# A change to a kernel

A Trainium2 kernel in raw Bass. Each change is traced through the code before it is run; then its result is given, and at the end why.

## The inputs

From the reference program:

~~~python
D_MODEL = 1024
BATCH = 1
SEQ = 256
DEPTH = 2
D_MIX = D_MODEL
SSD_INNER = D_MODEL // 2
SSD_HEAD_DIM = 64
SSD_HEADS = SSD_INNER // SSD_HEAD_DIM
SSD_GROUPS = 2
SSD_HEADS_PER_GROUP = SSD_HEADS // SSD_GROUPS
SSD_STATE = 64
SSD_CONV = 4
SSD_CHUNK = 128
SSD_CONV_DIM = SSD_INNER + 2 * SSD_GROUPS * SSD_STATE
DT_MIN = 0.001
DT_MAX = 0.1
MLA_HEADS = 4
MLA_Q_RANK = D_MODEL // 4
MLA_KV_RANK = D_MODEL // 8
MLA_NOPE = 64
MLA_ROPE = 32
MLA_V = 64
MLA_OUT = MLA_HEADS * MLA_V
MLA_SCALE = (MLA_NOPE + MLA_ROPE) ** -0.5
MLA_Q_BLOCK = 128
ROPE_THETA = 10000.0
GM_GROUPS = 4
GM_GROUP_DIM = 64
GM_WIDTH = GM_GROUPS * GM_GROUP_DIM
GM_CHUNK = 128
IN_SIZES = (SSD_INNER, SSD_INNER, SSD_GROUPS * SSD_STATE, SSD_GROUPS * SSD_STATE, SSD_HEADS,
            MLA_Q_RANK, MLA_KV_RANK, MLA_ROPE, GM_WIDTH, GM_WIDTH)
D_IN = sum(IN_SIZES)
D_FF = 2816
N_EXPERTS = 8
TOP_K = 2
DN_ALPHA = (2 * DEPTH) ** 0.25
DN_BETA = (8 * DEPTH) ** -0.25
LN_EPS = 1e-5
RMS_EPS = 1e-6
def setup_inputs(seed=0):
    out = dict(first_inputs(seed))
    for name, value in second_inputs(seed + 1).items():
        if name != "x":
            out[name + "_2"] = value
    return out
def setup_inputs(seed=0):
    import zlib
    import numpy as np
    out = dict(_drawn_inputs(seed))
    spreads = {}
    factors = {'ssd_conv_b': 3.813,
     'ssd_d': 4.956,
     'ssd_norm_w': 4.964,
     'mla_q_norm': 8.0,
     'mla_kv_norm': 8.0,
     'gm_ln_g': 8.0,
     'gm_ln_b': 8.0,
     'b_mod_2': 3.017,
     'norm_mix_2': 8.0,
     'moba_q_norm_2': 8.0,
     'moba_k_norm_2': 8.0,
     'moba_out_norm_2': 8.0,
     'diff_q_norm_2': 8.0,
     'diff_k_norm_2': 8.0,
     'diff_lambda_2': 4.617,
     'diff_subln_2': 8.0,
     'norm_ffn_2': 7.094}
    for name, (base, spread) in spreads.items():
        noise = np.random.default_rng([zlib.crc32(name.encode()), seed]).standard_normal(out[name].shape)
        drawn = base * np.exp(spread * noise) if base else spread * noise
        out[name] = __import__('jax').numpy.asarray(drawn.astype(out[name].dtype))
    for name, factor in factors.items():
        out[name] = (out[name] * factor).astype(out[name].dtype)
    return out
~~~

## The kernel

This version passes the check below. Parts that the changes do not touch are left out, as marked.

~~~python
from contextlib import ExitStack, nullcontext
import concourse.bass as bass
from concourse import mybir
# ... lines 4 to 10 stand in the diff
ALPHA = (2 * 2) ** 0.25
LAM_INIT = [0.2, 0.35550906759096926]
# ... lines 13 to 18 left out
C_ID, C_TRI, C_MASK, C_SM, C_IOTA, C_ROPE, C_INV, C_ONE = 0, 128, 256, 640, 768, 896, 960, 968
C_ALL = 1096
# ... lines 21 to 28 left out
    def last(self):
        return self.sem, self.n
class Counting:
    def wait_ge(self, sem, value):
        return self
    def then_inc(self, sem, by):
        return self
# ... lines 36 to 54 left out
        before, self.held[b] = self.held[b], key
        self.of_key[key] = self.tiles[b]
        return self.tiles[b], before
    def of(self, *key):
        return self.of_key.get(key, self.tiles[0])
def hybrid_kernel(nc, a, out):
    ctx = ExitStack()
    with ctx:
        def sb(name, shape, dt=F32):
            return ctx.enter_context(nc.sbuf_tensor(name, shape, dt))
# ... lines 65 to 67 left out
        def spaced(at=AT):
# ... lines 69 to 82 left out
        hA, hl = sb_over("hA", [128, 8, 256], "hl")
        hh = sb("hh", [128, 8, 256], F32R)
        spaced()
        XN, xl = sb_over("XN", [128, 2, 1024], "xl")
        YT, yl = sb_over("YT", [128, 8, 256], "yl")
        PT, PTr = sb_over("PT", [128, 4304], "PTr")
        YK = sb("YK", [128, 2, 1024])
        spaced()
        at_qk = (nc.sbuf_base + 31) // 32 * 32
        QK = sb("QK", [128, 4, 4, 256])
# ... lines 93 to 96 left out
        cols = sb("cols", [128, 8, 16])
        cst = sb("cst", [128, C_ALL])
# ... lines 99 to 102 left out
        both = sb("both", [128, 16])
        warm = sb("warm", [128, 1])
        csil = sb("csil", [128, 16])
        small = sb("small", [128, 2, 24])
# ... lines 107 to 123 left out
        st = sb("st", [128, 256])
        pos = sb("pos", [128, 2], I32)
# ... lines 126 to 131 stand in the diff
        flag = sb("flag", [128, 1], I32)
        sstat = sb("sstat", [128, 96])
        lam = sb("lam", [128, 2])
        le = sb("le", [128, 4])
        bank = [ctx.enter_context(nc.psum_tensor(f"bank{i}", [128, 512], F32)) for i in range(8)]
        Y = [bank[0:2], bank[2:4]]
        R = Banks(bank[4:8])
        R2 = Banks(bank[1:4])
        ident = cst[:, C_ID:C_ID + 128]
# ... lines 141 to 144 left out
        iota = cst[:, C_IOTA:C_IOTA + 128]
        rope1 = cst[:, C_ROPE:C_ROPE + 64].rearrange("p (t c) -> p t c", t=2)
        inv2 = cst[:, C_INV:C_INV + 8]
        ones = cst[:, C_ONE:C_ONE + 128]
        zc = PT[:, 0:1024].rearrange("p (t c) -> p t c", t=2)
        P1 = PT[:, 1024:2896].rearrange("p (t c) -> p t c", t=2)
        QKf = QK[:, :, :, :].rearrange("p a b c -> p (a b c)")
# ... lines 152 to 188 left out
        yh, ylo = PTr[:, 1536:2560], PTr[:, 2560:3584]
# ... lines 190 to 200 stand in the diff
            return [e for e in (2 * p - 1, 2 * p) if 0 <= e < 8]
        lg, eq, ix, o1, o2 = (sstat[:, 16 * i:16 * i + 16].rearrange("p (t c) -> p t c", t=2) for i in range(5))
        picked, posm = (st2[:, 16 * i:16 * i + 16].rearrange("p (t c) -> p t c", t=2) for i in range(2))
        rv1, rv2, ri1 = (sstat[:, 80 + 2 * i:82 + 2 * i] for i in range(3))
        columns, column = {}, [0]
        def stat(n, *name):
            if name not in columns:
                if column[0] + n > 256:
                    column[0] = 0
                columns[name] = st[:, column[0]:column[0] + n]
                column[0] += n
            return columns[name]
        def bc(v, shape):
            return v.to_broadcast(shape)
# ... lines 215 to 233 left out
        def krows(w):
            return w.rearrange("(k p) c -> p k c", p=128)
# ... lines 236 to 268 left out
        def weave(main, extra, lead=2, tail=1):
# ... lines 270 to 303 left out
                             mods((5, 2), (6, 0), (6, 1), (6, 2), (7, 0), (7, 1), (7, 2)) if l == 0 else []))
# ... lines 305 to 311 stand in the diff
               ("wout2", 0, 1), ("ffn2", 0, "w2", 10), ("wout2", 1, 1), ("ffn2", 1, "w2", 10)]
        sums = {}
# ... lines 314 to 344 left out
        main, many, few = Signals("main"), Signals("many"), Signals("few")
        s_acc, s_pool, s_drain = signal("acc"), signal("pool"), [signal("drain_" + e) for e in ("pe", "act", "dve")]
        s_ring = [signal(f"ring{i}", 16) for i in range(NS)]
        s_c2, s_cst, s_x, s_pa, s_pb, s_pd, s_sm, s_ang = (signal(n, 16) for n in ("c2", "cst", "x", "pa", "pb", "pd", "sm", "ang"))
# ... lines 349 to 354 left out
        def at(*name):
            if counting[0]:
                return main.act.sem, 0
            return when[name]
# ... lines 359 to 386 left out
        def tensor_program(pe):
            R.start()
            def psum(*key):
                ps, before = R.take(key)
                if before is not None:
                    pe.wait_ge(*at("free", *before))
                return ps
# ... lines 394 to 406 left out
            def busy(n, *free, ps=None):
                ps = ps or Y[0][0]
# ... lines 409 to 415 stand in the diff
                R.of_key["sum", m, j] = ps
# ... lines 417 to 447 left out
            def together(m):
                ps = psum("together", m)
                for j in range(2):
                    pe.wait_ge(*at("acc", m, j))
                    for i in range(8):
                        x = pe.matmul(ps[:, 8 * j + i:8 * j + i + 128], sums_at(m, j)[0][:, 128 * i:128 * i + 128], ones, start=True, stop=True)
                x.then_inc(*main.small(("sum", m, 0), ("sum", m, 1)))
            def summed(place):
                for m, j in sums.get(place, []):
# ... lines 457 to 459 left out
                    if j < 2:
# ... lines 461 to 464 left out
                        x.then_inc(*main.small(("sum", m, j)))
                    else:
                        pe.wait_ge(*at("acc", m, j))
                        for h in range(2):
# ... lines 469 to 475 stand in the diff
                        pe.wait_ge(*at(*name))
                    for kk in steps:
                        if t and kk == 2 and second_half:
                            pe.wait_ge(*at(*second_half))
                        if t == 0:
                            ban[kk] = psum(*key, kk)
                        for i in range(2):
# ... lines 483 to 489 stand in the diff
                    pe.wait_ge(*at("y", name, l, i))
# ... lines 491 to 637 left out
            def mixer1(l, m):
# ... lines 639 to 797 left out
                gate_block(1)
# ... lines 799 to 810 stand in the diff
                differences(1)
# ... lines 812 to 835 left out
            def mixer2(l, m):
# ... lines 837 to 920 left out
                to_features((*M, "yT"), YK, [[(*M, "moba", 0)]] * 2, (0,))
# ... lines 922 to 939 stand in the diff
                pe.matmul(ps[:, 0:8], tri, picked[:, 0, :], start=True, stop=True)
                for c, first in ((8, tri), (16, ones)):
                    pe.matmul(ps[:, c:c + 8], first, picked[:, 1, :], start=True, stop=False)
                    x = pe.matmul(ps[:, c:c + 8], ones, picked[:, 0, :], start=False, stop=True)
                x.then_inc(*main.small(("places",)))
# ... lines 945 to 950 stand in the diff
                    for t in range(2):
# ... lines 952 to 957 stand in the diff
                s = few
                def gather(p, q):
# ... lines 960 to 979 left out
                def turn(G):
                    ps = psum("u", G)
                    pe.wait_ge(*at("few", "u", G))
                    for c in range(2 * len(results_of(G % 6))):
                        x = pe.transpose(ps[:, 128 * c:128 * c + 128], U[:, 128 * c:128 * c + 128], ident)
                    x.then_inc(*s.turn(("few", "u turned", G)))
                def up(G, n):
                    e, g = divmod(G, 6)
                    ps, steps, c = psum("up", G, n), 8 // len(halves_of(g)), 256 * len(results_of(g))
                    for k in halves_of(g):
# ... lines 990 to 997 stand in the diff
                            if kc == 3 and n == "w1" and G:
                                turn(G - 1)
# ... lines 1000 to 1072 left out
            together(2)
            to_features(("h", 2), XN, [[("xn", 2, 0)], [("xn", 2, 1, 0)]], second_half=("xn", 2, 1, 1))
# ... lines 1075 to 1083 stand in the diff
            pe.wait_ge(*at("flag"))
            n = pe.value_load(flag[0:1, 0:1], min_val=0, max_val=256)
            state = R.i, list(R.held)
            with pe.If(n > 128):
# ... lines 1088 to 1139 left out
        def scalar_program(act):
# ... lines 1141 to 1158 left out
            def summed(place):
                for m, j in sums.get(place, []):
                    if j == 2:
                        for h in range(2):
                            act.wait_ge(*at("gatesum", m, h))
                            if h == 0 and m >= NG:
                                act.wait_ge(*at("r", m - NG, 1, 1))
                            ps = R2.of("gatesum", 0, h) if m == 0 else R.of("gatesum", m, h)
                            act.activation(gate[m % NG][:, 512 * h:512 * h + 512], ps[:, :], ACT.Identity, bias=(ones[:, 0:1] if m < 4 else 0.0)).then_inc(
                                *main.act(("gate", m, h), ("free", "gatesum", m, h)))
            def roots_next():
                if "roots" in roots:
                    act.wait_ge(*roots["roots"])
                act.activation(warm[:, :], ones[:, 0:1], ACT.Sqrt).then_inc(*main.act())
                roots["roots"] = main.act.last()
            def together(m):
                if m in TOGETHER:
                    act.wait_ge(*at("sum", m, 1))
                    act.activation(both[:, :], R.of("together", m)[:, 0:16], ACT.Copy).then_inc(*main.act(("sums", m), ("free", "together", m)))
            def layer_norm(i):
                roots_next()
                for t in range(2):
                    mv = stat(4, "ln", i)[:, 2 * t:2 * t + 2]
# ... lines 1182 to 1187 left out
            def rms_rows(m, ready):
                roots_next()
                ss = stat(4, "rms", m)
                for t in range(2):
                    for h in range(2):
                        c, v = slice(512 * h, 512 * h + 512), ss[:, 2 * t + h:2 * t + h + 1]
                        act.wait_ge(*at(*ready(t, h)))
                        act.activation(XN[:, t, c], X[:, t, c], ACT.Square, accum_out=v).then_inc(*main.act())
                        act.wait_ge(*main.act.last())
                        if h == 0:
                            act.activation(v, v, ACT.Identity, bias=eps[:, 1:2], scale=1.0 / 1024).then_inc(*main.act())
                        else:
                            act.wait_ge(*main.act.last())
                            act.activation(v, v, ACT.Sqrt, bias=ss[:, 2 * t:2 * t + 1], scale=1.0 / 1024).then_inc(*main.act(("rms", m, t, "sd")))
                    if t == 0:
# ... lines 1203 to 1209 stand in the diff
                        act.wait_ge(*at("cols", m, 1))
                    ps = R.of("h", m, odd)
# ... lines 1212 to 1221 stand in the diff
                        act.wait_ge(*at(*M, "yT", "turned", kk))
                        ps = R.of(*M, "yT", kk)
# ... lines 1224 to 1228 left out
                    else:
                        act.wait_ge(*at(*M, "yT", 2 * kk + 1))
# ... lines 1231 to 1287 left out
            def mixer1(l, m):
# ... lines 1289 to 1400 left out
                def scale(kc):
# ... lines 1402 to 1410 left out
                latents()
# ... lines 1412 to 1417 stand in the diff
                    feature_gates(c0)
# ... lines 1419 to 1451 left out
            def mixer2(l, m):
# ... lines 1453 to 1550 left out
                mixed(M, range(1), scale)
                sd((*M, "moba", 1), stat(8, *M, "moba ss", 1))
# ... lines 1553 to 1570 stand in the diff
                def rows_of(p, q, es):
                    ps = R.of("gather", p, q)
                    act.wait_ge(*at("few", "gathered", p, q))
# ... lines 1574 to 1597 left out
                def turn(G):
                    c = 256 * len(results_of(G % 6))
                    act.wait_ge(*at("few", "u turned", G))
                    if G >= 2:
                        act.wait_ge(*at("few", "down", G - 2))
                    act.activation(uhf[:, 512 * (G % 2):512 * (G % 2) + c], R.of("u", G)[:, 0:c], ACT.Copy).then_inc(*s.act(("few", "uh", G)))
# ... lines 1604 to 1647 left out
            def rows(tile, landed, r0, src):
                act.dma_start(tile[r0:r0 + src.shape[0], 0:src.shape[1]], src).then_inc(*landed)
# ... lines 1650 to 1672 left out
            act.wait_ge(*at("lambda sums"))
# ... lines 1674 to 1680 left out
            layer_norm(2)
# ... lines 1682 to 1694 stand in the diff
            with act.If(n > 128):
# ... lines 1696 to 1717 left out
        def vector_program(dve):
# ... lines 1719 to 1721 left out
            def settled():
                dve.wait_ge(*vec.last())
# ... lines 1724 to 1741 left out
                    dve.tensor_copy(cols[:, 0, 0:8], ps).then_inc(*vec(("cols", 0, 0)))
# ... lines 1743 to 1746 left out
                dve.scalar_tensor_tensor(cols[:, 0, 8:16], ps, 1.0, pD[:, 0:8], ALU.add, ALU.mult).then_inc(*vec(("cols", 0, 1)))
# ... lines 1748 to 1759 left out
            def together(m):
                for j in range(2):
                    while ("mod", m, j, 3) in mods_left:
                        gemv(mods_left.pop(0))
                dve.wait_ge(*at("sums", m))
                for j in range(2):
                    columns_of(m, j, both[:, 8 * j:8 * j + 8])
# ... lines 1767 to 1796 left out
                dve.tensor_scalar(ss, ss, 1.0 / n, eps, ALU.mult, ALU.add).then_inc(*vec((*name, "var")))
                dve.wait_ge(*at(*name, "sd"))
                dve.reciprocal(ss, ss).then_inc(*vec())
            def statistics(i, t, h, src, ready):
                dve.wait_ge(*at(*ready))
                dve.bn_stats(stat(12, "ln bs", i, t)[:, 6 * h:6 * h + 6], src[:, t, 512 * h:512 * h + 512]).then_inc(*vec())
            def spread(i, t):
                mv = stat(4, "ln", i).rearrange("p (t c) -> p t c", t=2)
                settled()
                dve.bn_aggr(mv[:, t, :], stat(12, "ln bs", i, t)).then_inc(*vec(("ln", i, t, "var")))
            def root_of(i, t):
                mv = stat(4, "ln", i).rearrange("p (t c) -> p t c", t=2)
# ... lines 1809 to 1812 left out
            def offset(i):
                mv = root_of(i, 0)
                dve.scalar_tensor_tensor(stat(1, "ln offset", i), mv[:, 0, 0:1], -1.0, mv[:, 0, 1:2], ALU.mult, ALU.mult).then_inc(*vec(("ln", i, 0, "offset")))
            def normalized(i, t, src):
                mv = root_of(i, t)
# ... lines 1818 to 1821 left out
            def layer_rows(i, rows, tiles=range(2), s=main):
                dve.wait_ge(*at("ln rows", i))
                for t in tiles:
                    dve.wait_ge(*at("xn", i, t))
                    dve.tensor_tensor(X[:, t, :], XN[:, t, :], rows[:, 0, :], ALU.mult).then_inc(*s.vec())
                    dve.wait_ge(*s.vec.last())
                    dve.tensor_tensor(X[:, t, :], X[:, t, :], rows[:, 1, :], ALU.add).then_inc(*s.vec(("x", i, t)))
            def root(m, t):
                v = stat(4, "rms", m)[:, 2 * t + 1:2 * t + 2]
                dve.wait_ge(*at("rms", m, t, "sd"))
                dve.reciprocal(v, v).then_inc(*vec(("rms", m, t, "root")))
                return v
            def scaled(m):
                v = root(m, 1)
                settled()
# ... lines 1837 to 1843 stand in the diff
                    ps = R.of("h", m, kk)
# ... lines 1845 to 1855 stand in the diff
                        dve.wait_ge(*at(*M, "yT", "turned", kk))
                        ps = R.of(*M, "yT", kk)
                        for i in range(2):
                            x = evac(YT[:, 2 * kk + i, :], ps[:, 256 * i:256 * i + 256])
                            x.then_inc(*vec((*M, "yT", 2 * kk + i), ("free", *M, "yT", kk)))
                    z = slice(2 * kk, 2 * kk + 2)
                    dve.wait_ge(*at(*M, "yh", kk))
                    dve.tensor_tensor(yl[:, z, :], YT[:, z, :], hh[:, z, :].bitcast(F32), ALU.subtract).then_inc(*vec(("y", name, l, kk)))
            def residual(m, t, h, y_of, ready, s=main):
# ... lines 1865 to 1875 left out
            def boundary(m, y_of, ready):
                for t in range(2):
                    for h in range(2):
                        residual(m, t, h, y_of, ready)
                        statistics(m + 1, t, h, XN, ("r", m, t, h))
                        if t == 1 and h == 0:
                            offset(m + 1)
                    spread(m + 1, t)
                normalized(m + 1, 1, XN)
# ... lines 1885 to 1988 left out
            def mixer1(l, m):
# ... lines 1990 to 2160 left out
                def late_features():
# ... lines 2162 to 2164 left out
                    x.then_inc(*vec(("y", "wout", l, 2), ("free", *M, "yT", 2)))
# ... lines 2166 to 2170 left out
                layer_rows(m, rows1, (1,))
# ... lines 2172 to 2181 stand in the diff
                block("win", 1792)
# ... lines 2183 to 2238 left out
                    def b8(v):
                        return bc(v.unsqueeze(2), [128, 2, 8, 8])
# ... lines 2241 to 2320 left out
            def router():
                def b8(v):
                    return bc(v.unsqueeze(2), [128, 2, 8])
                io = bc(iota8.unsqueeze(1), [128, 2, 8])
                def top(vm, oh):
                    settled()
                    dve.tensor_reduce(vm, lg, AXX, ALU.max).then_inc(*vec())
                    settled()
                    dve.tensor_tensor(eq, lg, b8(vm), ALU.not_equal).then_inc(*vec())
                    settled()
                    dve.scalar_tensor_tensor(ix, eq, 64.0, io, ALU.mult, ALU.add).then_inc(*vec())
                    settled()
# ... lines 2333 to 2362 stand in the diff
                dve.reciprocal(rv1, rv1).then_inc(*vec())
                settled()
                dve.tensor_tensor(rv2, rv2, rv1, ALU.mult).then_inc(*vec())
                settled()
                dve.tensor_tensor(o1, o1, b8(rv1), ALU.mult)
                dve.tensor_tensor(o2, o2, b8(rv2), ALU.mult).then_inc(*vec())
                settled()
# ... lines 2370 to 2386 stand in the diff
                        residual(3, t, h, lambda t, h: YK[:, t, 512 * h:512 * h + 512], lambda t, h: [("many", 7, "kept", t, h)], many)
            def moe_picked():
                s = few
                def places(p):
                    if p >= 2:
                        dve.wait_ge(*at("few", "gathered", p - 2, 1 if p == 2 else 3))
                    for e in experts_of(p):
                        if p >= 2 and e > 3:
                            dve.wait_ge(*at("few", "S turned", e - 4))
                        for t in range(2):
                            x = dve.tensor_scalar(ga_S[:, p % 2, t, pair_of(e)[1], :], iota, posm[:, t, e:e + 1], None, ALU.is_equal)
                    x.then_inc(*s.vec(("few", "S", p)))
                def rows_of(p, q, es):
                    dve.wait_ge(*at("few", "gathered", p, q))
# ... lines 2401 to 2411 left out
                    dve.tensor_tensor(hgl[e % 3][:, z, :], hg[e % 3][:, z, :], hgh[e % 3][:, z, :].bitcast(F32), ALU.subtract).then_inc(*s.vec(("few", "hg", e, "low", half)))
# ... lines 2413 to 2416 left out
                        dve.tensor_tensor(ylo[:, z], Y[e % 2][h][:, :], yh[:, z].bitcast(F32), ALU.subtract).then_inc(*s.vec(("few", "y", e, h)))
                def turn(G):
                    c = 256 * len(results_of(G % 6))
                    z = slice(512 * (G % 2), 512 * (G % 2) + c)
                    dve.wait_ge(*at("few", "uh", G))
                    dve.tensor_tensor(ulf[:, z], R.of("u", G)[:, 0:c], uhf[:, z].bitcast(F32), ALU.subtract).then_inc(
                        *s.vec(("few", "uT", G), ("free", "u", G)))
                def group(G):
# ... lines 2425 to 2432 left out
                        low_rows(e + 1, 0)
# ... lines 2434 to 2441 stand in the diff
                        dve.wait_ge(*at("few", "xh"))
                        dve.wait_ge(*at("few", "gathered", 0, 1))
                        dve.tensor_tensor(xl[:, :, :], XN[:, :, :], xh.bitcast(F32), ALU.subtract).then_inc(*s.vec(("few", "xl")))
                    low_halves(s, feeds(s, ("moe", e, "w3", g, 0)))
                    low_halves(s, feeds(s, ("moe", e, "w3", g, halves_of(g)[-1])))
                    dve.wait_ge(*at("few", "silu", G))
# ... lines 2448 to 2523 left out
            boundary(1, sums_in, lambda t, h: [("main", "ffn", 0, "result", t, h)])
            together(2)
# ... lines 2526 to 2539 stand in the diff
                moe_all()
# ... lines 2541 to 2580 left out
        def gpsimd_program(pool):
# ... lines 2582 to 2652 left out
            def lambdas():
                pool.wait_ge(*at("lambda exp"))
                for l in range(2):
                    pool.tensor_tensor(lam[:, l:l + 1], le[:, 2 * l + 1:2 * l + 2], le[:, 2 * l:2 * l + 1], ALU.subtract).then_inc(*s_pool())
                    pool.wait_ge(*s_pool.last())
                    pool.tensor_scalar(lam[:, l:l + 1], lam[:, l:l + 1], -LAM_INIT[l], None, ALU.add).then_inc(*s_pool(("lambda", l)))
            def after_mixer1(l):
# ... lines 2660 to 2662 left out
                pool.wait_ge(*at("Y", "wout", l, 1, 1))
                ln_rows(2 * l + 2, YTr if l else rows1, a["post_ln_g"][l, 1], a["post_ln_b"][l, 1])
# ... lines 2665 to 2670 stand in the diff
            for l in range(2):
# ... lines 2672 to 2675 left out
            for l in range(2):
                row(small[:, l, 0:8], a["ssd_dt_bias"][l], s_sm())
                row(small[:, l, 8:16], a["ssd_a_log"][l], s_sm())
# ... lines 2679 to 2685 stand in the diff
            edges(0)
# ... lines 2687 to 2697 left out
            bias(2, 0, 1, 2)
# ... lines 2699 to 2704 stand in the diff
            bias(6, 0, 1, 2)
            bias(7, 0, 1, 2)
        def sync_program(sp):
            def load(s, n):
                key, parts = plan[n]
# ... lines 2710 to 2722 left out
            def rows(tile, landed, r0, src):
                sp.dma_start(tile[r0:r0 + src.shape[0], 0:src.shape[1]], src).then_inc(*landed)
# ... lines 2725 to 2819 left out
~~~

## The check

Each version is built for the chip and then run in the instruction-level simulator with its race detector on. The run must end, and the outputs must be finite and agree with the reference within bounds. A version can fail by a data race, a semaphore race, a deadlock, NaN or inf, wrong values, a read of memory that it has not written, or a refusal by the build. The simulator fills memory that was never written with NaN and refuses most reads of bytes that still belong to an earlier tile. The race detector takes semaphore waits and drains, with what follows from them, as order. Queue order serves between TensorE's matmuls and transposes, except in the row-tile case below; on another engine it does not order a compute instruction's write after an earlier compute instruction's read, whatever the distance. It also counts as data races, when nothing orders them, two engines on one PSUM bank and 32-partition quadrant, reads included; two matmuls from different row tiles of one tiling mode into one bank and quadrant; and two Pool instructions in which different Q7 cores both read or both write the same 16 partitions, the cores being counted from each operand's start partition. A wait on an engine's compute instruction covers its earlier compute instructions. Most reads of SBUF or PSUM bytes last written under another tensor's name are refused, padding included.

## Change 1, to the kernel above

~~~diff
--- before.py
+++ after.py
@@ -4,7 +4,6 @@
 F32 = mybir.dt.float32
 I32 = mybir.dt.int32
 F32R = mybir.dt.float32r
-KEEP, WIDE = mybir.dt.bfloat16, 256
 ALU = mybir.AluOpType
 ACT = mybir.ActivationFunctionType
 AXX = mybir.AxisListType.X
@@ -126,6 +125,9 @@
         rp2 = sb("rp2", [128, 2, 2, 8])
         mlaw = sb("mlaw", [128, 1280])
         rtr = sb("rtr", [128, 8, 8])
+        rtm = sb("rtm", [128, 2, 8, 8])
+        rsum = sb("rsum", [128, 16])
+        rall = sb("rall", [128, 16])
         eps = sb("eps", [128, 2])
         comb = sb("comb", [128, 2, 8])
         st2 = sb("st2", [128, 48])
@@ -190,11 +192,11 @@
         U = PT[:, 3584:4096]
         hAf, hlf = (v[:, :, :].rearrange("p k c -> p (k c)") for v in (hA, hl))
         hT = QKf[:, 2048:4096].rearrange("p (k c) -> p k c", k=8)
+        rT = QKf[:, 2048:4096].rearrange("p (t k c) -> p t k c", t=2, k=8)
         hg = [QKf[:, 1024 * j:1024 * j + 1024].rearrange("p (k s) -> p k s", k=8) for j in range(2)] + [hAf[:, 1024:2048].rearrange("p (k s) -> p k s", k=8)]
         hgl = [hgl2[:, j] for j in range(2)] + [hlf[:, 1024:2048].rearrange("p (k s) -> p k s", k=8)]
         hgh = [hgh2[:, j] for j in range(2)] + [hlf[:, 0:1024].rearrange("p (k s) -> p k s", k=8)]
         xh = hh[:, :, :].rearrange("p (t k) c -> p t (k c)", t=2)
-        lgT = PT[0:8, 3584:3840]
         def pair_of(e):
             return (e + 1) // 2, (e + 1) % 2
         def experts_of(p):
@@ -305,7 +307,7 @@
         split = [key for key, _ in plan if key[0] != "mod" and key not in WHOLE]
         turn_of = {key: i for i, key in enumerate(split)}
         moe0, moe1 = turn_of["moe", 0, "w1", 0, 0], turn_of["moe", 7, "w2", 10]
-        EARLY = 2
+        EARLY = 3
         STAGE = [("win", 0, 1536), ("ffn", 0, "w1", 0, 1), ("win", 1, 1536), ("moe", 0, "w1", 0, 0),
                  ("win2", 0, 7), ("ffn2", 0, "w1", 0, 1), ("win2", 1, 7), ("ffn2", 1, "w1", 0, 1)]
         END = [("wout", 0, 1), ("ffn", 0, "w2", 10), ("wout", 1, 1), ("moe", 0, "w1", 0, 0),
@@ -409,7 +411,7 @@
                 for z in free:
                     pe.wait_ge(*at(*z))
                 for _ in range(n):
-                    pe.matmul(ps[:, :], ones.bitcast(KEEP)[:, 0:128], cst[:, 0:WIDE].bitcast(KEEP), start=True, stop=True)
+                    pe.matmul(ps[:, 0:128], ones, ident, start=True, stop=True)
             def gemv(key):
                 _, m, j, p = key
                 w, ps = ring[where[key] % NS][:, :].rearrange("p (k c) -> p k c", k=2), Y[0][j]
@@ -469,7 +471,7 @@
                             ps = psum("gatesum", m, h)
                             x = pe.matmul(ps[:, :], ones, v[:, 512 * h:512 * h + 512], start=True, stop=True)
                             x.then_inc(*main.small(("gatesum", m, h), ("sum", m, j)))
-            def to_features(key, src, ready, steps=range(4), second_half=None):
+            def to_features(key, src, ready, steps=range(4), second_half=None, s=main):
                 ban = {}
                 for t in range(2):
                     for name in ready[t]:
@@ -483,7 +485,7 @@
                             kc = 2 * kk + i
                             x = pe.transpose(ban[kk][:, 256 * i + 128 * t:256 * i + 128 * t + 128], src[:, t, 128 * kc:128 * kc + 128], ident)
                         if t:
-                            x.then_inc(*main.turn((*key, "turned", kk)))
+                            x.then_inc(*s.turn((*key, "turned", kk)))
             def out_block(name, l, i, y_free, first, tiles):
                 if 0 in tiles:
                     summed(turn_of[name, l, i])
@@ -799,12 +801,16 @@
                 feature_block(768)
                 gate_block(2)
                 latents_turned()
+                if l:
+                    together(3)
                 feature_block(1024)
                 gate_block(3)
                 latents_projected()
                 decays()
                 differences(0)
                 token_block(1792, 256)
+                if l:
+                    router_sums()
                 heads_turned()
                 mla = attention((*M, "mla"), mla_heads(l))
                 next(mla)
@@ -922,18 +928,35 @@
                 out_block("wout2", l, 3, [], False, (1,))
                 to_features((*M, "yT"), YK, [[(*M, "moba", 1)]] * 2, (1,))
                 last_blocks("wout2", l, 0, 1)
+            def router_sums():
+                ps = psum("router sums")
+                pe.wait_ge(*at("router parts"))
+                x = pe.matmul(ps[:, 0:16], ones, rsum[:, :], start=True, stop=True)
+                x.then_inc(*main.small(("router sums",)))
+            def rows_turned(t, half):
+                ps = psum("router rows", t, half)
+                for h in range(half + 1):
+                    pe.wait_ge(*at("r", 2, t, h))
+                for k in range(4):
+                    x = pe.transpose(ps[:, 128 * k:128 * k + 128], XN[:, t, 512 * half + 128 * k:512 * half + 128 * k + 128], ident)
+                x.then_inc(*main.turn(("router rows turned", t, half)))
+            def logits(ps, t, half):
+                pe.wait_ge(*at("router rows", t, half))
+                for k in range(4):
+                    kc = 4 * half + k
+                    x = pe.matmul(ps[:, 8 * t:8 * t + 8], rT[:, t, kc, :], rtm[:, 0, kc, :], start=kc == 0, stop=kc == 7)
+                if t and half:
+                    x.then_inc(*main.small(("router",)))
             def router():
+                rows_turned(0, 0)
+                rows_turned(0, 1)
+                rows_turned(1, 0)
+                rows_turned(1, 1)
                 ps = psum("router")
-                pe.wait_ge(*at("router rows"))
-                for kc in range(8):
-                    pe.wait_ge(*at("hT", 3, kc))
-                    x = pe.matmul(ps[0:8, 0:256], rtr[:, kc, :], hT[:, kc, :], start=kc == 0, stop=kc == 7)
-                x.then_inc(*main.small(("router",)))
-                ps = psum("router turned")
-                pe.wait_ge(*at("router rows made"))
-                for t in range(2):
-                    x = pe.transpose(ps[:, 8 * t:8 * t + 8], lgT[:, 128 * t:128 * t + 128], ident[0:8, 0:8])
-                x.then_inc(*main.turn(("router turned",)))
+                logits(ps, 0, 0)
+                logits(ps, 0, 1)
+                logits(ps, 1, 0)
+                logits(ps, 1, 1)
                 summed((3, "router"))
                 ps = psum("places")
                 pe.wait_ge(*at("picked"))
@@ -945,6 +968,8 @@
             def gather_first(half):
                 ps = psum("gather", 0, half)
                 if half == 0:
+                    for t in range(2):
+                        pe.wait_ge(*at("xn", 3, t))
                     pe.wait_ge(*at("few", "S", 0))
                 for k in range(4):
                     kc = 4 * half + k
@@ -952,6 +977,7 @@
                         x = pe.matmul(ps[:, 128 * k:128 * k + 128], XN[:, t, 128 * kc:128 * kc + 128], ga_F[:, 0, t, 1, :], start=t == 0, stop=t == 1)
                 x.then_inc(*main.small(("few", "gathered", 0, half)))
             def moe_all():
+                to_features(("h", 3), XN, [[], []], s=many)
                 y_free = {("moe", e): [("r", 2, t, h) if e == 0 else ("many", e - 1, "kept", t, h) for t in range(2) for h in range(2)] for e in range(8)}
                 swiglu(many, [("moe", e) for e in range(8)], 3, y_free)
             def moe_picked():
@@ -990,8 +1016,8 @@
                         wh, wl = weights(s, "moe", e, n, g, k)
                         for q in range(steps):
                             kc, z = steps * k + q, slice(c * q, c * q + c)
-                            if n == "w1" and g == 0 and q == 0:
-                                pe.wait_ge(*at("few", "hg", e, "low", k))
+                            if n == "w1" and g == 0 and (q == 0 or e == 0 and q == 2):
+                                pe.wait_ge(*at("few", "hg", e, "low", 2 * k + q // 2 if e == 0 else k))
                             x = product(ps[:, 0:c], hgh[e % 3][:, kc, :], hgl[e % 3][:, kc, :], wh[:, z], wl[:, z], kc == 0, kc == 7)
                             if kc == 3 and steps == 4:
                                 x.then_inc(*s.prod(("use", "few", ("moe", e, n, g, k))))
@@ -1075,9 +1101,6 @@
             busy(2, ("r", 1, 0, 0))
             mixer1(1, 2)
             summed((2, "end"))
-            together(3)
-            to_features(("h", 3), XN, [[("xn", 3, 0)], [("xn", 3, 1, 0)]], second_half=("xn", 3, 1, 1))
-            busy(2, ("r", 2, 0, 0))
             router()
             gather_first(0)
             gather_first(1)
@@ -1203,7 +1226,7 @@
                         act.wait_ge(*at("rms", m, 0, "root"))
                         act.activation(XN[:, 0, :], X[:, 0, :], ACT.Copy, scale=ss[:, 1:2]).then_inc(*main.act(("n", m, 0)))
                 together(m)
-            def modulated(m):
+            def modulated(m, s=main):
                 for odd in (1, 3):
                     act.wait_ge(*at("h", m, "turned", odd))
                     if odd == 1:
@@ -1212,10 +1235,10 @@
                     for i in range(2):
                         kc = 2 * odd + i
                         x = act.activation(hT[:, kc, :], ps[:, 256 * i:256 * i + 256], ACT.Identity, bias=cols[:, m, kc:kc + 1], scale=cols[:, m, 8 + kc:9 + kc])
-                        x.then_inc(*main.act(("hT", m, kc), ("free", "h", m, odd)))
+                        x.then_inc(*s.act(("hT", m, kc), ("free", "h", m, odd)))
                 for kk in order_of(m):
                     act.wait_ge(*at("hT", m, 2 * kk + 1))
-                    act.activation(hh[:, 2 * kk:2 * kk + 2, :], hT[:, 2 * kk:2 * kk + 2, :], ACT.Copy).then_inc(*main.act(("hh", m, kk)))
+                    act.activation(hh[:, 2 * kk:2 * kk + 2, :], hT[:, 2 * kk:2 * kk + 2, :], ACT.Copy).then_inc(*s.act(("hh", m, kk)))
             def mixed(M, steps, scale):
                 for kk in steps:
                     if kk < 2:
@@ -1412,6 +1435,8 @@
                 feature_block(512)
                 feature_block(768)
                 latents_turned()
+                if l:
+                    together(3)
                 feature_block(1024)
                 latents_projected()
                 for c0 in (512, 768, 1024):
@@ -1553,18 +1578,43 @@
                 mixed(M, range(1, 2), scale)
                 out_block(0)
                 out_block(1)
+            def router():
+                def rows(t, half):
+                    act.wait_ge(*at("router rows turned", t, half))
+                    act.activation(rT[:, t, 4 * half:4 * half + 4, :], R.of("router rows", t, half)[:, :].rearrange("p (k c) -> p k c", k=4), ACT.Copy).then_inc(
+                        *main.act(("router rows", t, half), ("free", "router rows", t, half)))
+                def root(t):
+                    v = stat(4, "ln", 3)[:, 2 * t + 1:2 * t + 2]
+                    act.wait_ge(*at("ln", 3, t, "var"))
+                    act.activation(v, v, ACT.Sqrt, bias=eps[:, 0:1]).then_inc(*main.act(("ln", 3, t, "sd")))
+                roots_next()
+                root(0)
+                rows(0, 0)
+                rows(0, 1)
+                rows(1, 0)
+                root(1)
+                for t in range(2):
+                    act.wait_ge(*at("router rows turned", t, 1))
+                    act.wait_ge(*at("ln", 3, t, "offset"))
+                    act.activation(XN[:, t, :], XN[:, t, :], ACT.Identity, bias=stat(2, "ln offset", 3)[:, t:t + 1], scale=stat(4, "ln", 3)[:, 2 * t + 1:2 * t + 2]).then_inc(
+                        *main.act(("xn", 3, t)))
             def first_rows():
-                act.wait_ge(*at("few", "gathered", 0, 0))
-                for k in range(4):
-                    x = act.activation(hg[0][:, k, :], R.of("gather", 0, 0)[:, 128 * k:128 * k + 128], ACT.Identity, bias=cols[:, 3, k:k + 1], scale=cols[:, 3, 8 + k:9 + k])
-                x.then_inc(*main.act(("free", "gather", 0, 0)))
-                act.wait_ge(*main.act.last())
-                for half in range(2):
-                    if half:
-                        act.wait_ge(*at("few", "hg", 0, 3))
-                    z = slice(4 * half, 4 * half + 4)
-                    act.activation(hgh[0][:, z, :], hg[0][:, z, :], ACT.Copy).then_inc(*main.act(("few", "hgh", 0, half)))
+                for q in (0, 2):
+                    half = q // 2
+                    act.wait_ge(*at("few", "gathered", 0, half))
+                    for k in range(2):
+                        kc = 2 * q + k
+                        x = act.activation(hg[0][:, kc, :], R.of("gather", 0, half)[:, 128 * k:128 * k + 128], ACT.Identity, bias=cols[:, 3, kc:kc + 1], scale=cols[:, 3, 8 + kc:9 + kc])
+                    x.then_inc(*main.act())
+                    for p in (q, q + 1):
+                        if p == q:
+                            act.wait_ge(*main.act.last())
+                        else:
+                            act.wait_ge(*at("few", "hg", 0, p))
+                        act.activation(hgh[0][:, 2 * p:2 * p + 2, :], hg[0][:, 2 * p:2 * p + 2, :], ACT.Copy).then_inc(
+                            *main.act(("few", "hgh", 0, p), *([("free", "gather", 0, half)] if p > q else [])))
             def moe_all():
+                modulated(3, many)
                 swiglu(many, *[("moe", e) for e in range(8)])
             def moe_picked():
                 s = few
@@ -1682,13 +1732,13 @@
             modulated(2)
             mixer1(1, 2)
             summed((2, "end"))
-            layer_norm(3)
-            modulated(3)
+            router()
+            high_halves(main, moe0 + 1)
+            summed((3, "router"))
             high_halves(main, moe0 + EARLY - 1)
-            summed((3, "router"))
+            first_rows()
             act.wait_ge(*at("router margins"))
             act.activation(rv2, rv2, ACT.Exp).then_inc(*main.act(("router exp",)))
-            first_rows()
             act.wait_ge(*at("flag"))
             n = act.value_load(flag[0:1, 0:1], min_val=0, max_val=256)
             begun = done[0]
@@ -1837,7 +1887,7 @@
                 for h in range(2):
                     c = slice(512 * h, 512 * h + 512)
                     dve.tensor_scalar(XN[:, 1, c], X[:, 1, c], v, None, ALU.mult).then_inc(*vec(("n", m, 1, h)))
-            def modulated(m):
+            def modulated(m, s=main):
                 for kk in (0, 2):
                     dve.wait_ge(*at("h", m, "turned", kk))
                     dve.wait_ge(*at("cols", m, 1))
@@ -1845,11 +1895,11 @@
                     for i in range(2):
                         kc = 2 * kk + i
                         x = dve.tensor_scalar(hT[:, kc, :], ps[:, 256 * i:256 * i + 256], cols[:, m, 8 + kc:9 + kc], cols[:, m, kc:kc + 1], ALU.mult, ALU.add)
-                        x.then_inc(*vec(("hT", m, kc), ("free", "h", m, kk)))
+                        x.then_inc(*s.vec(("hT", m, kc), ("free", "h", m, kk)))
                 for kk in order_of(m):
                     z = slice(2 * kk, 2 * kk + 2)
                     dve.wait_ge(*at("hh", m, kk))
-                    dve.tensor_tensor(hl[:, z, :], hT[:, z, :], hh[:, z, :].bitcast(F32), ALU.subtract).then_inc(*vec(("h", m, kk)))
+                    dve.tensor_tensor(hl[:, z, :], hT[:, z, :], hh[:, z, :].bitcast(F32), ALU.subtract).then_inc(*s.vec(("h", m, kk)))
             def mixed(M, steps, name, l, evac):
                 for kk in steps:
                     if kk >= 2:
@@ -2172,10 +2222,15 @@
                 feature_block(512)
                 time_steps_after()
                 feature_block(768)
+                if l:
+                    together(3)
+                    router_parts()
                 feature_block(1024)
                 decays()
                 roped()
                 differences(0)
+                if l:
+                    router_sums()
                 mla = attention((*M, "mla"), mla_heads(l), MLA_SCALE)
                 next(mla)
                 differences(1)
@@ -2333,30 +2388,33 @@
                     dve.tensor_reduce(ri1, ix, AXX, ALU.min).then_inc(*vec())
                     settled()
                     dve.tensor_tensor(oh, io, b8(ri1), ALU.is_equal).then_inc(*vec())
+                settled()
+                dve.wait_ge(*at("places' numbers"))
                 dve.wait_ge(*at("router"))
-                dve.tensor_copy(lgT, R.of("router")[0:8, 0:256]).then_inc(*vec(("router rows made",), ("free", "router")))
-                dve.wait_ge(*at("router turned"))
-                dve.tensor_copy(lg, R.of("router turned")[:, 0:16].rearrange("p (t c) -> p t c", t=2)).then_inc(*vec(("free", "router turned")))
+                for t in range(2):
+                    x = dve.scalar_tensor_tensor(lg[:, t, :], R.of("router")[:, 8 * t:8 * t + 8], stat(4, "ln", 3)[:, 2 * t + 1:2 * t + 2], eq[:, t, :], ALU.mult, ALU.add)
+                x.then_inc(*vec(("free", "router")))
                 top(rv1, o1)
                 settled()
                 dve.scalar_tensor_tensor(lg, o1, -3.0e38, lg, ALU.mult, ALU.add).then_inc(*vec())
                 top(rv2, o2)
                 settled()
                 dve.tensor_tensor(picked, o1, o2, ALU.add).then_inc(*vec(("picked",)))
-                layer_rows(3, YK, (1,))
                 settled()
                 ps = R.of("places")
                 dve.wait_ge(*at("places"))
-                dve.tensor_reduce(st2[:, 32:33], ps[:, 16:24], AXX, ALU.max)
-                dve.tensor_tensor(posm, ps[:, 0:16].rearrange("p (t c) -> p t c", t=2), picked, ALU.mult).then_inc(*vec(("free", "places")))
-                settled()
-                dve.tensor_copy(flag[:, :], st2[:, 32:33]).then_inc(*vec(("flag",)))
-                dve.tensor_scalar(posm, posm, 1.0, None, ALU.subtract).then_inc(*vec())
-                dve.tensor_tensor(rv2, rv2, rv1, ALU.subtract).then_inc(*vec(("router margins",)))
+                dve.tensor_tensor(posm, ps[:, 0:16].rearrange("p (t c) -> p t c", t=2), picked, ALU.mult).then_inc(*vec())
                 settled()
                 for t in range(2):
                     x = dve.tensor_scalar(ga_S[:, 0, t, 1, :], iota, posm[:, t, 0:1], None, ALU.is_equal)
                 x.then_inc(*vec(("few", "S", 0)))
+                dve.tensor_reduce(st2[:, 32:33], ps[:, 16:24], AXX, ALU.max).then_inc(*vec(("free", "places")))
+                settled()
+                dve.tensor_copy(flag[:, :], st2[:, 32:33]).then_inc(*vec(("flag",)))
+                dve.tensor_tensor(rv2, rv2, rv1, ALU.subtract).then_inc(*vec(("router margins",)))
+            def gates_of_picked():
+                def b8(v):
+                    return bc(v.unsqueeze(2), [128, 2, 8])
                 dve.wait_ge(*at("router exp"))
                 dve.tensor_scalar(rv1, rv2, 1.0, None, ALU.add).then_inc(*vec())
                 settled()
@@ -2370,17 +2428,53 @@
                 dve.tensor_tensor(comb[:, :, :], o1, o2, ALU.add).then_inc(*vec())
                 settled()
             def first_rows():
-                dve.wait_ge(*at("few", "gathered", 0, 1))
-                for k in range(4):
-                    x = dve.tensor_scalar(hg[0][:, 4 + k, :], R.of("gather", 0, 1)[:, 128 * k:128 * k + 128], cols[:, 3, 12 + k:13 + k], cols[:, 3, 4 + k:5 + k], ALU.mult, ALU.add)
-                x.then_inc(*vec(("free", "gather", 0, 1), ("few", "hg", 0, 3)))
+                for q in (1, 3):
+                    half = q // 2
+                    dve.wait_ge(*at("few", "gathered", 0, half))
+                    for k in range(2):
+                        kc = 2 * q + k
+                        x = dve.tensor_scalar(hg[0][:, kc, :], R.of("gather", 0, half)[:, 256 + 128 * k:384 + 128 * k], cols[:, 3, 8 + kc:9 + kc], cols[:, 3, kc:kc + 1], ALU.mult, ALU.add)
+                    x.then_inc(*vec(("few", "hg", 0, q)))
+                    settled()
+                    for p in (q - 1, q):
+                        z = slice(2 * p, 2 * p + 2)
+                        dve.wait_ge(*at("few", "hgh", 0, p))
+                        dve.tensor_tensor(hgl[0][:, z, :], hg[0][:, z, :], hgh[0][:, z, :].bitcast(F32), ALU.subtract).then_inc(*vec(("few", "hg", 0, "low", p)))
+            def router_parts():
+                dve.wait_ge(*at("router rows landed"))
+                dve.wait_ge(*at("cols", 3, 1))
+                for i, c in ((0, 8), (1, 0)):
+                    x = dve.tensor_tensor(rtm[:, i], rtr[:, :, :], bc(cols[:, 3, c:c + 8].unsqueeze(2), [128, 8, 8]), ALU.mult)
+                x.then_inc(*vec())
                 settled()
-                for half in range(2):
-                    z = slice(4 * half, 4 * half + 4)
-                    dve.wait_ge(*at("few", "hgh", 0, half))
-                    dve.tensor_tensor(hgl[0][:, z, :], hg[0][:, z, :], hgh[0][:, z, :].bitcast(F32), ALU.subtract).then_inc(*vec(("few", "hg", 0, "low", half)))
+                dve.tensor_reduce(rsum[:, :].rearrange("p (i e) -> p i e", i=2), rtm[:, :, :, :].rearrange("p i k e -> p i e k"), AXX, ALU.add).then_inc(*vec(("router parts",)))
+            def router_sums():
+                dve.wait_ge(*at("router sums"))
+                dve.tensor_copy(rall[:, :], R.of("router sums")[:, 0:16]).then_inc(*vec(("free", "router sums")))
+            def to_router():
+                def shifted(t):
+                    mv = stat(4, "ln", 3)
+                    dve.wait_ge(*at("ln", 3, t, "sd"))
+                    dve.reciprocal(mv[:, 2 * t + 1:2 * t + 2], mv[:, 2 * t + 1:2 * t + 2]).then_inc(*vec())
+                    settled()
+                    off = stat(2, "ln offset", 3)[:, t:t + 1]
+                    dve.scalar_tensor_tensor(off, mv[:, 2 * t:2 * t + 1], -1.0, mv[:, 2 * t + 1:2 * t + 2], ALU.mult, ALU.mult).then_inc(*vec(("ln", 3, t, "offset")))
+                    settled()
+                    dve.scalar_tensor_tensor(eq[:, t, :], rall[:, 0:8], off, rall[:, 8:16], ALU.mult, ALU.add).then_inc(*vec())
+                for t in range(2):
+                    for h in range(2):
+                        residual(2, t, h, sums_in, lambda t, h: [("Y", "wout", 1, t, h)])
+                        statistics(3, t, h, XN, ("r", 2, t, h))
+                        if t == 1 and h == 0:
+                            shifted(0)
+                    spread(3, t)
+                dve.wait_ge(*at("router rows turned", 1, 1))
+                dve.tensor_copy(rT[:, 1, 4:8, :], R.of("router rows", 1, 1)[:, :].rearrange("p (k c) -> p k c", k=4)).then_inc(
+                    *vec(("router rows", 1, 1), ("free", "router rows", 1, 1)))
+                shifted(1)
             def moe_all():
-                layer_rows(3, YK, (0,), many)
+                modulated(3, many)
+                layer_rows(3, YK, (0, 1), many)
                 swiglu(many, *[("moe", e) for e in range(8)])
                 for t in range(2):
                     for h in range(2):
@@ -2434,8 +2528,8 @@
                     low_halves(s, feeds(s, ("moe", e, "w1", g, halves_of(g)[-1])))
                     if g == 1 and e:
                         results(e - 1)
-                    if G == 1:
-                        layer_rows(3, YK, (0,), few)
+                    if G in (1, 4):
+                        layer_rows(3, YK, (G // 4,), few)
                     if e == 7 and g in (4, 5):
                         weighed(g - 4)
                     if G == 2:
@@ -2526,14 +2620,12 @@
             modulated(2)
             mixer1(1, 2)
             summed((2, "end"))
-            boundary(2, sums_in, lambda t, h: [("Y", "wout", 1, t, h)])
-            together(3)
-            modulated(3)
+            to_router()
             router()
             summed((3, "router"))
+            first_rows()
             low_halves(main, moe0 + EARLY - 1)
-            first_rows()
-            settled()
+            gates_of_picked()
             n = dve.value_load(flag[0:1, 0:1], min_val=0, max_val=256)
             begun, summed_up = done[0], (list(mods_left), s_acc.n)
             with dve.If(n > 128):
@@ -2665,6 +2757,8 @@
             for z, v in ((0, 1e-5), (1, 1e-6)):
                 x = pool.memset(eps[:, z:z + 1], v)
             x.then_inc(*s_pool(("eps",)))
+            pool.wait_ge(*at("cst"))
+            pool.tensor_scalar(iota, iota, 1.0, None, ALU.add).then_inc(*s_pool(("places' numbers",)))
             bias(0, 0, 1, 2)
             pool.wait_ge(*at("arrived", 1))
             pool.dma_start(pos[:, :], a["positions_2"][0].rearrange("(t p) -> p t", p=128), allow_slow_non_contiguous=True).then_inc(*s_ang())
@@ -2679,7 +2773,7 @@
                 row(small[:, l, 16:24], a["ssd_d"][l], s_sm())
                 for j, nm in enumerate(("moba_q_norm_2", "moba_k_norm_2", "diff_q_norm_2", "diff_k_norm_2")):
                     row(nrm[:, l, j, :], a[nm][l], s_sm())
-            pool.dma_start(rtr[:, :, :], krows(a["moe_router"][0])).then_inc(*s_sm(("small",), ("router rows",)))
+            pool.dma_start(rtr[:, :, :], krows(a["moe_router"][0])).then_inc(*s_sm(("small",), ("router rows landed",)))
             spatial_rows(0)
             latent_weights(0)
             bias(1, 0, 1)
@@ -2699,6 +2793,7 @@
             bias(3, 0, 1, 2)
             edges(1)
             after_mixer1(1)
+            pool.wait_ge(*at("few", "hg", 0, 3))
             bias(4, 2)
             bias(5, 0, 1, 2)
             pool.wait_ge(*at("h", 5, 1))
~~~

### Trace

**Step 1. The hunks in order.**
- Constants `KEEP, WIDE` go.
- New SBUF: `rtm` [128,2,8,8], `rsum` and `rall` [128,16]: 512+64+64 = 640 bytes per partition.
- `rT` views columns 2048 to 4096 of `QKf`, the bytes of `hT`. `lgT` goes.
- `EARLY` becomes 3.
- `busy` is now an fp32 matmul of `ones` by `ident`.
- `to_features` and `modulated` take a signal set `s`.
- `together(3)` moves into `mixer1` for l=1 on three engines; `router_parts` and `router_sums` are added there.
- The PE router transposes raw `XN` rows, then forms logits in one bank, columns 0:8 and 8:16.
- `gather_first` waits for `("xn", 3, t)`; `moe_all` makes `h` itself.
- The first expert's waits become `2 * k + q // 2`.
- ACT and DVE get new `router`/`to_router`, and `first_rows` splits by pairs of feature blocks.
- DVE's places and gates are reordered; `layer_rows(3, ...)` moves.
- Pool adds 1 to `iota`, and waits for `("few", "hg", 0, 3)` before `bias(4, 2)`.

**Step 2. Is the logit arithmetic the same?** The old path gave Σ w·(s·(x−mean)·rstd + b). The new path has `rtm[:, 0]` = w·s and `rtm[:, 1]` = w·b. `rsum` sums over k and `ones` sums over partitions, so `rall[:, 0:8]` = Σws and `rall[:, 8:16]` = Σwb. `shifted` sets `eq` = Σws·off + Σwb with off = −mean·rstd. The router then adds `ps`·rstd. The algebra agrees. PE's read of `rtm` follows its own wait `at("router parts")`.

**Step 3. Do the two logit groups disturb each other in one bank?** The calls run (0,0), (0,1), (1,0), (1,1). The group for t=0 ends at kc=7 before t=1 starts with `start=kc == 0`. The PSUM page of the Trainium skill says that a first matmul clears bits over the bank, not data, so the finished columns 0:8 survive.

**Step 4. Do the transposes, `rT` and the in-place `XN` meet unordered?** `rows_turned(t, half)` waits for `("r", 2, t, h)`. ACT copies (0,0), (0,1) and (1,0); DVE copies (1,1); each posts `("router rows", t, half)`, and `logits` waits for it. R has four banks, so `psum("router")` needs one of the row banks freed, which those copies post. ACT normalizes `XN[:, t, :]` after `"router rows turned", t, 1`, which covers PE's earlier transposes, and after `"ln", 3, t, "offset"`, which DVE issues after its statistics. The sd, reciprocal and offset are chained by waits. These accesses are ordered.

**Step 5. Can ACT, DVE and PE lock up in the new router?** DVE's `shifted(0)` needs ACT's `root(0)`, which needs only `spread(3, 0)`. DVE's copy of (1,1) needs PE, which needs `r` of t=1, already posted. ACT's `root(1)` follows `rows(1, 0)`, which PE supplies. There is no cycle in the printed lines.

**Step 6. Is the count from 1 consistent?** `iota` now holds one-based numbers and `posm` drops its subtraction of 1. An unpicked row has 0, which matches none of 1..128. In `top`, `io` serves both the minimum and the equality, so a common shift cancels if `iota8` shares these bytes. DVE waits for `at("places' numbers")` first. Any other readers of `iota` would be in omitted lines.

**Step 7. Does Pool's new wait close a cycle?** `("few", "hg", 0, 3)` is posted by DVE's `first_rows`, which follows `summed((3, "router"))`. If that place needed `bias(4, 2)`, there would be a cycle. The contents of `sums` are left out, so nothing is decided here.

**Step 8. `first_rows`, by trips.** PE writes `ps = psum("gather", 0, half)`: half 0 fills one whole bank, columns 0:512, for kc 0 to 3, and posts `("few", "gathered", 0, 0)`.

ACT, q=0: half = 0. It waits for `at("few", "gathered", 0, 0)`, then reads `R.of("gather", 0, 0)` columns 0:128 and 128:256 into `hg[0]` kc 0 and 1.

DVE, q=1: half = 1 // 2 = 0. It waits for the same `at("few", "gathered", 0, half)` and reads `R.of("gather", 0, half)[:, 256 + 128 * k:384 + 128 * k]`, columns 256:512 of the same bank on the same 128 partitions, into kc 2 and 3.

Is there a wait between these reads? DVE's wait on `("few", "hgh", 0, p)` comes after its two PSUM reads. ACT's wait on `("few", "hg", 0, 1)` comes at p=1, after ACT's own PSUM reads. Both handshakes sit behind the reads.

Second trip: ACT q=2 waits for `gathered 0 1`. Before it, ACT has waited for `hg 0 1`, which orders only DVE's first reads. DVE q=3 has waited for `hgh 0 1`, which comes before ACT's q=2 reads. Again both engines enter one bank freely, columns 0:256 and 256:512.

**Step 9. Could something earlier order them?** The removed code gave ACT all of bank `gather 0 0` and DVE all of `gather 0 1`, so each engine had its own bank. Ordering ACT's read before DVE's would need DVE to wait, directly or through another engine, for an ACT increment made at or after that read. The first such one that DVE waits for is `hgh 0 0`, after its own read. The other direction would need ACT to wait, directly or through another engine, for a DVE increment at or after DVE's read; `hg 0 1` is the first, and it is too late. What stands in front, `summed` and `high_halves`, is issued before the reads and cannot order them. The PSUM page of the Trainium skill says that ScalarE and VectorE on one bank and quadrant collide even for two reads at disjoint columns, and asks for a semaphore per bank × quadrant. The check counts that as a data race.

**Step 10. Remaining places.** The free of `gather` is posted by ACT after it has seen `hg 0 q+1`, so both readers are covered. PE's index `2 * k + q // 2` matches the four `low` posts if k runs over 0 and 1. `together(3)` sits in the same relative place on the three engines; whether its mods have landed rests on the omitted plan. In `moe_all`, empty ready lists are covered by `gather_first`, which waited for `("xn", 3, t)`. The 640 bytes are small growth, and `lgT` was only a view.

**Step 11. Weighing.** The unordered ACT and DVE reads of one bank are visible in full and hold on every schedule, in `gather 0 0` and again in `gather 0 1`. The possible cycle of step 7 and the placement of `together(3)` stay open in omitted lines and rank below. The forecast is a data race by PSUM bank conflict in `first_rows`.

Verdict before the run: it fails with a data race (chance of passing: 12 in 100).

### Result

The version failed with a data race.

~~~text
PsumBankConflict: PSUM bank conflict (core 0): Activation READ(bank7) and the earlier DVE READ(bank7) both use PSUM bank 7, partitions 0-31, and nothing orders them: the earlier instruction is DVE instruction #579 and engine Activation is only synchronized with DVE instructions through #574.
Prior Instruction I-7085 : DVE TensorScalarPtr out=[dt.float32@QK_set+384:[[4096, 128], [1, 128]]] in=[dt.float32@bank7_set+384:[[512, 128], [1, 128]], dt.float32@cols_set+59:[[128, 128], [1, 1]], dt.float32@cols_set+51:[[128, 128], [1, 1]]] op0=AluOpType.mult reverse0=False op1=AluOpType.add reverse1=False apply_transpose=False is_tensor_scalar_addr=False is_scalar_tensor_tensor=False is_tensor_tensor_scan=False negate_second_output=False  update:S[s_main_vec]++1
Current Instruction I-2542 : ACT Activation wait:S[s_main_small]>=69 out=[dt.float32@QK_set:[[4096, 128], [1, 128]]] in=[dt.float32@bank7_set:[[512, 128], [1, 128]], dt.float32@cols_set+48:[[128, 128], [1, 1]], dt.float32@cols_set+56:[[128, 128], [1, 1]], 0] func=ActivationFunctionType.Identity 
~~~

## Trying a fix

Steps 8 and 9 found this fault. The message shows its first trip: DVE #579 reads bank7 columns 384:512 with `cols` 59 and 51, so kc=3; Activation I-2542 reads columns 0:128 with `cols` 48 and 56, kc=0. The repair here is to order the reads in both trips.

~~~diff
--- before.py
+++ after.py
@@ -1606,5 +1606,5 @@
                         kc = 2 * q + k
                         x = act.activation(hg[0][:, kc, :], R.of("gather", 0, half)[:, 128 * k:128 * k + 128], ACT.Identity, bias=cols[:, 3, kc:kc + 1], scale=cols[:, 3, 8 + kc:9 + kc])
-                    x.then_inc(*main.act())
+                    x.then_inc(*main.act(("few", "first rows read", q)))
                     for p in (q, q + 1):
                         if p == q:
@@ -2432,4 +2432,5 @@
                     half = q // 2
                     dve.wait_ge(*at("few", "gathered", 0, half))
+                    dve.wait_ge(*at("few", "first rows read", q - 1))
                     for k in range(2):
                         kc = 2 * q + k
~~~

ACT now names the increment on its last read of each gather bank, and DVE waits for it before its own reads, so both banks pass from ACT to DVE. No count changes. DVE already waited for the later `hgh` 0 and 2 in the same trips, and ACT needs `hg` 1 and 3 only after its reads, so no new cycle shows. The main risk is a second fault in `moe_all`, the staging with `EARLY` 3, or other left-out readers. Chance of passing: 77 in 100.

The patched version read memory that it had not written, or went out of bounds.

~~~text
RuntimeError: Attempt to read data for sbuf tensor XN (id: 27) accessed memory that's potentially conflicting with
  - xl_56 (line 65, 
~~~

### A second try, on top of the first

The run shows the bank conflict gone; another fault that it hid now shows. The message, cut after `line 65, `, reports a read of `XN` where bytes were last written as `xl`. `sb_over("XN", [128, 2, 1024], "xl")` lays the two over each other. In the picked path DVE, at `G == 2`, writes all of `xl[:, :, :]` from `XN` and `xh`. The change spreads the layer rows by `if G in (1, 4)`: tile 0 is done at G=1, but tile 1 at G=4 reads `XN[:, 1, :]`, two groups after `xl` replaced it. Before the change tile 1 was done in `router`. The repair must finish both reads before the `xl` write of G=2. G=1 is the printed place; the order (1, 0) keeps tile 0's signal last, as before. `moe_all` writes no `xl` in printed lines before its own `layer_rows`.

~~~diff
--- before.py
+++ after.py
@@ -2530,6 +2530,6 @@
                     if g == 1 and e:
                         results(e - 1)
-                    if G in (1, 4):
-                        layer_rows(3, YK, (G // 4,), few)
+                    if G == 1:
+                        layer_rows(3, YK, (1, 0), few)
                     if e == 7 and g in (4, 5):
                         weighed(g - 4)
~~~

Both `XN` reads now precede the `xl` write of G=2 in DVE's order, and `layer_rows` waits for each multiply before its addition, so the write after the reads is ordered too. The number of increments stays the same, and both tiles' `("xn", 3, t)` are posted before the gathers. What remains is a left-out reader of `XN` or `YK`, or a fault later in the expert loop that no run has reached yet. Chance of passing: 80 in 100.

The patched version passed the check.

The pass shows that no read of `XN` under the wrong name that the check refuses remains on the path that ran, the picked one; no message shows the path through `moe_all` being run. It does not show that the order (1, 0) was needed, as no run tested (0, 1). The patch cures both faults, though it was not run on a chip. It gives up ACT and DVE reading one gather bank at once, and the spread of the layer rows over two groups. By the printed order tile 1 could also stand at G=2, since `layer_rows` is placed above the `xl` write.

## Why change 1 failed

The deciding rule, in the message and the PSUM page of the Trainium skill, is that two engines may not use one bank and quadrant unordered, reads included. Before the change each engine had a whole gather bank to itself. The page measured wrong data and error 1004 when such reads overlap, so a chip would be exposed; not run there.

The second fault falls under the check's rule that most reads of bytes last written under another tensor's name are refused. Before the change DVE read tile 1 of `XN` in `router` and tile 0 at G=1, both ahead of the `xl` write. This is more than a matter of names: after G=2 the bytes hold the differences of `XN` and `xh`, so a chip too would take those in place of the normalized rows of tile 1; this was not run there.

The trace in hindsight. Steps 8 and 9 decided the first fault and hold. The second pair that step 8 named, in `gather 0 1`, has no message; the patched version orders it as well. The second fault was not forecast: step 1 noted that `layer_rows(3, ...)` moves, but no step followed tile 1 to G=4, past the `xl` write at G=2. Steps 6, 7 and 10 left doubts on unprinted lines: other readers of `iota`, the cycle through Pool's wait on `("few", "hg", 0, 3)`, and the placement of `together(3)`. The patched version leaves those three untouched and passes, which speaks against all three.

To carry over. When work on a PSUM tile is re-split between ScalarE and VectorE by column, check which bank and quadrant each engine reads and, where they are the same, whether a wait stands between the reads themselves; disjoint columns and read-only use do not help. When a read is moved later, check also what is written over its bytes in between, under any name.
